# A change to a kernel

A Trainium2 kernel in raw Bass. Each change is traced through the code before it is run; then its result is given, and at the end why.

## The inputs

From the reference program:

~~~python
D_MODEL = 1024
BATCH = 1
SEQ = 128
DEPTH = 2
DEC_BATCH = 1
DEC_SEQ = 256
PAST_LEN = 128
GRID_W = 64
HEAD_DIM = 64
A_HEADS = 4
A_KV = 2
WINDOW = 128
B_HEADS = 4
B_KV = 2
Q_BLOCK = 128
ROPE_THETA = 10000.0
ROPE_QUARTER = HEAD_DIM // 4
SSM_HEADS = 8
SSM_HEAD_DIM = 64
D_SSM = SSM_HEADS * SSM_HEAD_DIM
SSM_GROUPS = 2
SSM_STATE = 64
CONV_W = 3
CHUNK = 128
XBC_DIM = D_SSM + 2 * SSM_GROUPS * SSM_STATE
D_MIX = A_HEADS * HEAD_DIM + B_HEADS * HEAD_DIM + D_SSM
IN_SIZES = (A_HEADS * HEAD_DIM, A_KV * HEAD_DIM, A_KV * HEAD_DIM,
            B_HEADS * HEAD_DIM, B_KV * HEAD_DIM, B_KV * HEAD_DIM,
            D_SSM, XBC_DIM, 2 * SSM_HEADS)
D_IN = (A_HEADS + 2 * A_KV + B_HEADS + 2 * B_KV) * HEAD_DIM + D_SSM + XBC_DIM + 2 * SSM_HEADS
N_EGROUPS = 4
EXPERTS_PER_GROUP = 4
N_EXPERTS = N_EGROUPS * EXPERTS_PER_GROUP
TOP_K_IN_GROUP = 2
D_EXPERT = 256
EPS = 1e-6
kernel_name = 'hymba_prefix_diffusion_step'
f32 = jnp.float32
~~~

The reference program's inputs, by name, type and shape:

~~~text
x_prompt: float32 [1, 128, 1024]
x_sample: float32 [1, 256, 1024]
cache_a_k: float32 [1, 2, 128, 2, 64]
cache_a_v: float32 [1, 2, 128, 2, 64]
cache_b_k: float32 [1, 2, 128, 2, 64]
cache_b_v: float32 [1, 2, 128, 2, 64]
state_ssm_fwd: float32 [1, 2, 8, 64, 64]
state_ssm_bwd: float32 [1, 2, 8, 64, 64]
c: float32 [1, 1024]
c_ctx: float32 [1024]
norm1_g: float32 [2, 1024]
norm2_g: float32 [2, 1024]
final_norm_g: float32 [1024]
w_ada: float32 [2, 1024, 6144]
b_ada: float32 [2, 6144]
w_in: float32 [2, 1024, 2320]
a_sink: float32 [2, 4]
q_norm_g: float32 [2, 64]
k_norm_g: float32 [2, 64]
conv_w: float32 [2, 3, 768]
conv_b: float32 [2, 768]
dt_bias: float32 [2, 2, 8]
a_log: float32 [2, 2, 8]
d_skip: float32 [2, 8]
ssm_norm_g: float32 [2, 512]
w_out: float32 [2, 1024, 1024]
w_router_group: float32 [2, 1024, 4]
b_router_group: float32 [2, 4]
w_router_expert: float32 [2, 1024, 16]
b_router_expert: float32 [2, 16]
w_gate: float32 [2, 16, 1024, 256]
w_up: float32 [2, 16, 1024, 256]
w_down: float32 [2, 16, 256, 1024]
~~~

## The kernel

This version passes the check below. Parts that the changes do not touch are left out, as marked.

~~~python
from contextlib import ExitStack
import numpy as np
import concourse.bass as bass
from concourse import mybir
from concourse.alu_op_type import AluOpType as ALU
ACT = mybir.ActivationFunctionType
F32 = mybir.dt.float32
F32R = mybir.dt.float32r
BF16 = mybir.dt.bfloat16
I32 = mybir.dt.int32
AX = mybir.AxisListType
P = 128
DEPTH, D, SEQ, DEC = 2, 1024, 128, 256
KD = D // P
TILES = (SEQ + DEC) // P
TOK = TILES * P
HD = 64
NH, NKV = 4, 2
SH, SG, DS = 8, 2, 512
XBC, DT = 768, 16
DT_PAD = 32
D_IN = 2320
OFF_B, OFF_Z, OFF_XBC, OFF_DT = 512, 1024, 1536, 2304
NG, EPG, FE = 4, 4, 256
NE = NG * EPG
EPS = 1e-6
SCALE = HD ** -0.5
# ... lines 28 to 33 left out
PARTS = 6
# ... lines 35 to 39 left out
N_PROW = 92
T_DTB, T_AL, T_DSK, T_SINK, T_BG, T_BE, T_GQK = 0, 16, 32, 40, 44, 48, 64
N_TAB = T_GQK + 6 * HD
# ... lines 43 to 45 left out
R_PICK = R_EIGHT + DT
N_PCOL = R_PICK + 2 * (NG + NE)
AT_TAB = 0
AT_WR = AT_TAB + DEPTH * N_TAB
# ... lines 50 to 65 left out
    key = np.arange(DEC)[None, :]
# ... lines 67 to 90 left out
def parameters(i):
    t = np.zeros((P, N_PARAMS), np.float32)
    tab = t[:, AT_TAB:AT_WR].reshape(P, DEPTH, N_TAB)
# ... lines 94 to 98 left out
        for name, at in (("dt_bias", T_DTB), ("a_log", T_AL), ("d_skip", T_DSK), ("a_sink", T_SINK),
                         ("b_router_group", T_BG), ("b_router_expert", T_BE)):
# ... lines 101 to 114 left out
BLOCKS = [(m, t) for m in range(TILES) for t in range(2)]
HEADS = [(m, t, kv, i) for m, t in BLOCKS for i in range(2) for kv in range(NKV)]
PAIRS = len(HEADS) // 2
# ... lines 118 to 167 left out
def layer_steps(l):
# ... lines 169 to 182 left out
    at = heads.index(("scores", 2))
    heads[at:at] = [("ssm_off", 1)]
    at = heads.index(("scores", 3))
    heads[at:at] = [("ssm_off", 2)]
    at = heads.index(("scale", PAIRS - 1)) + 1
    heads[at:at] = [("wsplit", 0)]
    at = heads.index(("scores", 2))
# ... lines 190 to 209 left out
    at = experts.index(("combine",))
    experts[at:at] = ahead[4:]
    if ahead:
        at = experts.index(("weights", 0))
        experts[at:at] = [("ada_turn", l + 1, 0)]
    if l + 1 in ROUNDED:
        at = experts.index(("turn_hid", 0, NE - 1))
# ... lines 217 to 219 left out
def build(nc, a, a_out):
# ... lines 221 to 263 left out
        return key[0] in ("w_hi", "h_hi")
# ... lines 265 to 269 left out
    for n, key in enumerate(pieces):
        if key in late:
# ... lines 272 to 279 left out
        if key in held_by:
# ... lines 281 to 283 left out
        elif key in [("ada", x, 1, k) for x in ROUNDED for k in (2, 3)]:
# ... lines 285 to 294 left out
        for n, key in enumerate(more_pieces):
            key = (key[0], l, *key[1:])
            place[key], in_slot[key] = more_slots[n % len(more_slots)], n // len(more_slots) + 1
    with ExitStack() as ctx:
        def sb(name, shape, dt=F32, c=ctx):
            return c.enter_context(nc.sbuf_tensor(name, shape, dt))[:]
# ... lines 301 to 307 left out
                n[0] += 1
                return n[0]
            return more
        xT = sb("xT", [P, KD, TOK])
# ... lines 312 to 318 stand in the diff
            ring_r = sb("ring_r", [P, RING, PIECE], F32R, c=shared)
        with ExitStack() as shared:
            sb("ring_front", [P, KD * TOK + H_AT * PIECE], c=shared)
            hT_hi = sb("hT_hi", [P, KD, TOK], F32R, c=shared)
# ... lines 323 to 328 left out
        tab = par[:, AT_TAB:AT_WR].rearrange("p (l n) -> p l n", l=DEPTH)
# ... lines 330 to 337 left out
        amul = sb("amul", [P, DEPTH, 2, KD, 2])
        eps_col = sb("eps_col", [P, 1])
        sides = sb("sides", [P, 2, P], F32R)
        ones = sb("ones", [P, P])
# ... lines 342 to 348 stand in the diff
        def c_(name, n=P):
            return const[:, C_AT[name]:C_AT[name] + n]
        mix = ExitStack()
        with mix:
            row = sb("row", [P, TILES, 1024], c=mix)
            with ExitStack() as after_gate:
                m_hi = sb("m_hi", [P, 4, TOK], F32R, c=after_gate)
            z = sb("z", [P, TILES, DS], c=mix)
            with ExitStack() as after_scan:
                o_lo = sb("o_lo", [P, 4, TOK], F32R, c=after_scan)
            xbc = sb("xbc", [P, 6, TOK], c=mix)
            with ExitStack() as after_scores:
                o_hi = sb("o_hi", [P, 4, TOK], F32R, c=after_scores)
            with ExitStack() as ahead_of_qk:
                w_hi0 = sb("w_hi0", [P, PIECE], F32R, c=ahead_of_qk)
            qkT = sb("qkT", [P, 6, TOK], c=mix)
            with ExitStack() as ahead_of_state:
# ... lines 366 to 373 left out
            dtd = sb("dtd", [P, TILES, SH], c=mix)
            skip = sb("skip", [P, TILES, SH], c=mix)
            cbd = sb("cbd", [P, 32], c=mix)[:, 0:2]
            with ExitStack() as shared_late:
                pT = sb("pT", [P, 2, NKV, 3, 2, P], c=shared_late)
                oT = sb("oT", [P, 4, TOK], c=shared_late)
            with ExitStack() as ahead_of_masks:
                h_f = sb("h_f", [P, KD, TOK], c=ahead_of_masks)
            ud = sb("ud", [P, 2, 2, SH, P], F32R, c=mix)
            da_hi = sb("da_hi", [P, TILES, DT], F32R, c=mix)
            da_lo = sb("da_lo", [P, TILES, DT], c=mix)
            mm = sb("mm", [P, SH, P], c=mix)
            cbw = sb("cbw", [P, SH, P], c=mix)
            hin = sb("hin", [P, 2, 2 * P], c=mix)
            tmp = sb("tmp", [P, 3, DS], c=mix)
            stout = sb("stout", [P, 2, 4, HD], c=mix)
            dts = sb("dts", [P, TILES, DT], c=mix)
# ... lines 391 to 399 stand in the diff
        with moe:
            splits.append(sb("split2", [P, 2, PIECE], F32R, c=moe))
            h_hi = sb("h_hi", [P, TILES, KD, P], F32R, c=moe)
            h_lo = sb("h_lo", [P, TILES, KD, P], F32R, c=moe)
            sel = sb("sel", [P, TILES, NG, P], F32R, c=moe)
            with ExitStack() as ahead_of_gather:
# ... lines 406 to 408 left out
            with ExitStack() as ahead_of_gather:
# ... lines 410 to 444 left out
        const_in, pcol_in, par_in = (sem(n) for n in ("const_in", "pcol_in", "par_in"))
        x_in = [sem(f"x_in{half}") for half in range(2)]
        dve_step, act_step, pool_step = (sem(n) for n in ("dve_step", "act_step", "pool_step"))
# ... lines 448 to 450 left out
        setup_act, setup_dve = sem("setup_act"), sem("setup_dve")
        sig, per = {}, {}
        dve_steps, act_steps, pool_steps = counter(), counter(), counter()
# ... lines 454 to 460 stand in the diff
        more_full = [[sem(f"more{l}_bank{b}_full") for b in range(7)] for l in range(DEPTH)]
        more_read = [[sem(f"more{l}_bank{b}_read") for b in range(8)] for l in range(DEPTH)]
        more_ring = [{b: sem(f"more{l}_ring{b}_full") for b in more_slots} for l in range(DEPTH)]
        more_units = [sem(f"more{l}_units_spent") for l in range(DEPTH)]
        more_sig = [{n: sem(f"more{l}_{n}") for n in ("sel", "sgl", "yhi", "whi", "wlo", "hthi", "sq", "fold")} for l in range(DEPTH)]
# ... lines 466 to 470 left out
        more_fills, more_reads = [[0] * 8 for _ in range(DEPTH)], [[0] * 8 for _ in range(DEPTH)]
        more_units_count = [counter() for _ in range(DEPTH)]
# ... lines 473 to 478 left out
        def fill(key, b=None):
# ... lines 480 to 492 left out
        def bank(key):
            return psum[:, uses[key][0], :]
        def filled(key):
            return full_sem(key), 1
        def full(key):
            return full_sem(key), uses[key][1]
        def was_read(key):
            return read_sem(key), 1
# ... lines 501 to 523 left out
        def in_hi(l, name):
            return sig["in_hi"], per["in_hi"] * l + IN_HI[l][name]
        def in_lo(l, name):
# ... lines 527 to 556 left out
        def _(pe):
            ident = c_("ident")
            def ada(l, t, k):
# ... lines 560 to 568 left out
                if k == KD - 1:
                    last.then_inc(*filled(key))
# ... lines 571 to 573 left out
            def ada_turn(l, t):
# ... lines 575 to 578 left out
                last.then_inc(*filled(("adaT", l, t)))
            def keep(key, n, b):
                pe.wait_ge(*fill(key, b))
                for i in range(n):
                    last = pe.matmul(bank(key), ident_b, mask_b.rearrange("p b k -> p (b k)"), start=True, stop=True,
                                     skip_group_check=True)
                    if i == n - 2:
                        last.then_inc(*filled(key))
                last.then_inc(*was_read(key))
            def sums(l, n):
# ... lines 589 to 596 left out
                last.then_inc(*filled(key))
# ... lines 598 to 600 left out
            def first(j):
# ... lines 602 to 609 left out
                last.then_inc(*filled(key))
                used_with(key, key)
            def first_turn(j):
# ... lines 613 to 615 left out
                for i in range(2):
                    last = pe.matmul(psum[:, 7, 2 * i:2 * i + 2], ada_rows[:, i * P:(i + 1) * P], pcol[:, R_QUADS:R_QUADS + 2],
                                     start=True, stop=True, skip_group_check=True)
                last.then_inc(*filled(key))
# ... lines 620 to 622 left out
            def dt_rows(l):
                pe.wait_ge(*taken(("dtT", l)))
                pe.wait_ge(*fill(("dt", l), uses["dtT", l][0]))
                dst = bank(("dt", l))[:, TOK:TOK + TILES * DT]
                for m in range(TILES):
# ... lines 628 to 633 stand in the diff
                pe.wait_ge(sig["shift_wr"], per["shift_wr"] * l + 1)
                pe.wait_ge(*fill(key, 5))
                dst = bank(key)
                pe.matmul(dst[:, 0:n], ones, shift_sum.rearrange("p j n -> p (j n)"), start=True, stop=True, skip_group_check=True)
                for j in range(2):
                    last = pe.transpose(dst[0:96, (1 + j) * P:(2 + j) * P], shift_in[:, j, :].bitcast(F32), ident)
                last.then_inc(*filled(key))
            def router(l, c):
# ... lines 642 to 646 left out
                pe.matmul(dst[:, 0:TOK], wr_x[:, c, :, :].rearrange("p b n -> p (b n)"), x_hi[:, c % 2, :], start=(c == 0),
                          stop=(c == KD - 1), skip_group_check=True)
                last = pe.matmul(dst[0:64, 0:TOK], wr_x[:, c, 0:2, :].rearrange("p b n -> p (b n)"), x_lo[:, c % 2, :], start=False,
                                 stop=(c == KD - 1), skip_group_check=True)
                last.then_inc(*(filled(key) if c == KD - 1 else (sig["routed"], 1)))
            def moe(l, kind, arg):
                if kind == "weights":
# ... lines 654 to 663 left out
                    last.then_inc(*filled(("cwT", l, p)))
                    for g in range(NG):
# ... lines 666 to 669 left out
                        last.then_inc(*filled(("selT", l, p, g)))
# ... lines 671 to 676 left out
                    last.then_inc(*filled(("cwg", l, p)))
                elif kind == "gather":
# ... lines 679 to 681 left out
                    for n in range(KD * arg[1], KD * (arg[1] + 1)):
# ... lines 683 to 697 left out
                        last.then_inc(*filled(("xg", l, p, t, i)))
# ... lines 699 to 771 left out
            for l in range(DEPTH):
                for step in STEPS[l]:
# ... lines 774 to 782 left out
                    elif kind == "xbc":
# ... lines 784 to 786 left out
                        for i in range(KD // 2):
# ... lines 788 to 792 left out
                            for kk in range(2):
# ... lines 794 to 807 left out
                                if k % 4 == 3:
                                    for q in range(4):
                                        at = k - 3 + q
# ... lines 811 to 879 left out
                    elif kind == "turn_qk":
# ... lines 881 to 884 left out
                        for t in range(2):
                            pe.wait_ge(*fill(("qkT", l, m, t)))
                            dst = bank(("qkT", l, m, t))
                            for i in range(3):
                                at = t * OFF_B + i * P
                                last = pe.transpose(dst[:, i * P:(i + 1) * P], row[:, m, at:at + P], ident)
                            last.then_inc(*filled(("qkT", l, m, t)))
                    elif kind == "ssm_in":
# ... lines 893 to 903 left out
                        for g in range(2):
# ... lines 905 to 909 left out
                            last.then_inc(*filled(("bg1" if g else "bg", l, m)))
                        if m == 0:
# ... lines 912 to 919 left out
                            last.then_inc(*filled(("cum", l)))
                    elif kind == "seg":
# ... lines 922 to 924 left out
                        for g in range(2):
                            pe.wait_ge(*fill(("seg", l, m, g)))
# ... lines 927 to 932 left out
                            last.then_inc(*filled(("seg", l, m, g)))
                    elif kind == "ssm_y":
                        m = arg[0]
                        for g in range(2):
                            pe.wait_ge(*taken(("seg", l, m, g)))
# ... lines 938 to 945 left out
                        last.then_inc(*filled(("ydiag", l, m)))
# ... lines 947 to 962 left out
                        last.then_inc(*filled(("state", l, m)))
                    elif kind == "ssm_off":
# ... lines 965 to 967 left out
                        for g in range(2):
# ... lines 969 to 974 left out
                                                 src[g * 64:g * 64 + 64, :], start=True, stop=True)
                            last.then_inc(*filled(("yoff", l, m, g)))
                    elif kind == "scores":
# ... lines 978 to 983 stand in the diff
                                    pe.wait_ge(*taken(("qkT", l, mq, tq)))
                        m, t, _, i = HEADS[2 * v]
                        for kv in range(NKV):
                            pe.wait_ge(*fill(("scores", l, 2 * v + kv)))
                        dsts = [bank(("scores", l, 2 * v + kv)) for kv in range(NKV)]
                        half = [slice(kv * 64, kv * 64 + 64) for kv in range(NKV)]
                        keys = slice(0, P) if m == 0 else slice(P, TOK)
                        width = P if m == 0 else DEC
# ... lines 992 to 999 stand in the diff
                                                 ckT[half[kv], l, t, :], start=False, stop=True,
                                                 skip_group_check=True)
                                if t == 1:
                                    last.then_inc(*filled(("scores", l, 2 * v + kv)))
# ... lines 1004 to 1012 stand in the diff
                        for u in (2 * v, 2 * v + 1):
# ... lines 1014 to 1020 stand in the diff
                        m, t = BLOCKS[b]
                        for u in range(4 * b, 4 * b + 4):
                            pe.wait_ge(*taken(("turn", l, u)))
                        pe.wait_ge(*fill(("values", l, b)))
                        dst = bank(("values", l, b))
                        chunks = 1 if m == 0 else 3
                        for c in range(chunks):
                            for kv in range(NKV):
                                at = t * OFF_B + 384 + kv * HD
                                v = row[:, 0 if m == 0 else 1 + c, at:at + HD] if c < 2 else \
                                    cv[:, l, t, kv * HD:(kv + 1) * HD]
                                last = pe.matmul(dst[kv * 64:kv * 64 + 64, 0:2 * P], v,
                                                 pT[:, b % 2, kv, c, :, :].rearrange("p i q -> p (i q)"),
                                                 start=(c == 0), stop=(c == chunks - 1))
                        last.then_inc(*filled(("values", l, b)))
                    elif kind == "turn_mix":
                        pe.wait_ge(sig["yn"], per["yn"] * l + 1)
                        for c in range(4, KD):
                            pe.wait_ge(*fill(("mix", l, c)))
# ... lines 1040 to 1042 left out
                            last.then_inc(*filled(("mix", l, c)))
                    elif kind == "wout":
                        for n, (half, part) in enumerate(OUT_UNITS):
                            pe.wait_ge(sig["mlo"], per["mlo"] * l + n + 1)
                            if half == 0:
                                if part:
                                    for k in range(4, KD):
                                        pe.wait_ge(*taken(("mix", l, k)))
                                else:
                                    pe.wait_ge(sig["olo"], per["olo"] * l + 1)
                            hi, lo = out_parts(n)
                            a_hi, a_lo = (m_hi, m_lo) if part else (o_hi, o_lo)
                            for c in range(4 * half, 4 * half + 4):
# ... lines 1056 to 1064 left out
                                if not part:
                                    last.then_inc(*filled(("wout", l, c)))
# ... lines 1067 to 1084 left out
                    elif kind == "hshift":
# ... lines 1086 to 1088 left out
                        pe.matmul(bank(("hrow", l, m, half)), std_r[0:96, m * P:(m + 1) * P],
                                  blk[0:96, 1 if m else 0, 4 * half:4 * half + 4, :].rearrange("p c n -> p (c n)"), start=False,
                                  stop=True, skip_group_check=True).then_inc(*filled(("hrow", l, m, half)))
# ... lines 1092 to 1099 left out
                    elif kind == "logits":
# ... lines 1101 to 1104 left out
                        for m in range(TILES):
                            at = R_PICK + (n if m else 0)
# ... lines 1107 to 1140 left out
        def _(sp):
# ... lines 1142 to 1144 left out
            def load(key):
                dst = slot(key)
                kind, l, at = key[0], key[1], key[2:]
# ... lines 1148 to 1214 left out
        def _(act):
# ... lines 1216 to 1250 left out
            def masked_rest(m):
                for d, tri in enumerate(("incl_f", "incl_b")):
                    for h in range(SH):
                        ins = act.activation(ud[:, 1, d, h, :], c_(tri), ACT.Copy,
                                             scale=da_lo[:, m, SH * d + h:SH * d + h + 1])
# ... lines 1256 to 1286 left out
            def norm(l, n):
# ... lines 1288 to 1300 left out
                for c in range(KD):
                    act.wait_ge(sig["hx"], per["hx"] * (l - 1) + (1, 2, 3, 3, 4, 4, 4, 4)[c])
                    for j, part in ((0, slice(0, P)), (1, slice(P, TOK))):
                        ins = act.activation(hT_hi[:, c, part], hT[:, c, part], ACT.Identity, scale=amul[:, l, 0, c, j:j + 1],
                                             bias=mods[:, l, SH1 + c, j:j + 1])
# ... lines 1306 to 1363 left out
            for l in range(DEPTH):
                for step in STEPS[l]:
# ... lines 1366 to 1399 left out
                    elif kind == "h_split":
# ... lines 1401 to 1406 left out
                        act.copy(hT_hi[:, part, :], hT[:, part, :]).then_inc(sig["in_hi"], 1)
                    elif kind == "xbc":
                        if l == 0:
                            act.wait_ge(par_in, 16)
                            act.activation(a_exp, tab[:, :, T_AL:T_AL + DT], ACT.Exp).then_inc(setup_act, 1)
                        def middle_tap(c):
# ... lines 1413 to 1416 left out
                            act.activation(xbc[:, c, :], bank(key)[:, 0:TOK], ACT.Identity, scale=cw, bias=cb).then_inc(sig["conv"], 1)
# ... lines 1418 to 1423 left out
                        act.activation(dtw[:, 2, :], dtw[:, 1, :], ACT.Ln, bias=one_col).then_inc(sig["dt_r"], 1)
# ... lines 1425 to 1438 left out
                    elif kind == "rows":
# ... lines 1440 to 1446 left out
                        if g == 2:
                            act.copy(z[:, m, :], src).then_inc(*was_read(key))
                            continue
                        act.copy(row[:, m, g * 512:g * 512 + 256].rearrange("p (b a d) -> p a b d", a=2, b=2),
                                 src[:, 0:256].rearrange("p (a b d) -> p a b d", a=2, b=2))
                        act.copy(row[:, m, g * 512 + 256:(g + 1) * 512], src[:, 256:512]).then_inc(*was_read(key))
                    elif kind == "prep":
                        m = arg[0]
                        act.wait_ge(sig["bss"], per["bss"] * l + m + 1)
                        act.activation(nrm[:, 8:14], nrm[:, 0:6], ACT.Ln, bias=eps_col, scale=1.0 / HD).then_inc(act_step, 1)
                        act.wait_ge(act_step, act_steps())
                        act.activation(nrm[:, 16:22], nrm[:, 8:14], ACT.Exp, scale=-0.5).then_inc(sig["brs"], 1)
                    elif kind == "turn_qk":
                        m = arg[0]
                        for t in range(2):
# ... lines 1462 to 1468 stand in the diff
                        act.wait_ge(*full(key))
                        src = bank(key)
                        if m:
                            act.wait_ge(sig["xd"], per["xd"] * l + m)
                            act.wait_ge(*full(("ydiag", l, m - 1)))
                        act.copy(xs, src).then_inc(*was_read(key))
                        if m:
                            act.wait_ge(*taken(("seg", l, m - 1, 1)))
                        else:
# ... lines 1478 to 1480 left out
                            act.activation(ex.rearrange("p k d m h -> p (k d m h)"), src, ACT.Exp).then_inc(*was_read(key))
                        act.wait_ge(sig["dtd"], per["dtd"] * l + 1)
                        for h in range(SH):
                            ins = act.activation(cbw[:, h, :], c_("incl_f"), ACT.Identity, scale=dtd[:, m, h:h + 1],
                                                 bias=dts[:, m, SH + h:SH + h + 1])
                        ins.then_inc(sig["wb"], 1)
                    elif kind == "seg":
                        m = arg[0]
                        for g in range(2):
                            act.wait_ge(*full(("seg", l, m, g)))
                            src = bank(("seg", l, m, g))
                            act.activation(src, src, ACT.Exp).then_inc(sig["seg"], 1)
                    elif kind == "ssm_y":
                        if arg[0] == 0:
# ... lines 1495 to 1497 left out
                            act.copy(stout.rearrange("p a b n -> p (a b n)"), src).then_inc(*was_read(key))
                    elif kind == "silu_z":
                        for m in range(TILES):
                            act.wait_ge(*taken(("row", l, m, 2)))
                        act.activation(z, z, ACT.Silu).then_inc(sig["zs"], 1)
                        act.preload_act_table_set("natural_log_exp_and_others")
# ... lines 1504 to 1510 stand in the diff
                            act.wait_ge(*full(key))
# ... lines 1512 to 1522 stand in the diff
                            m, _, kv, i = HEADS[u]
                            b, chunks = u // 4, 1 if m == 0 else 3
                            key = ("turn", l, u)
# ... lines 1526 to 1529 left out
                            act.copy(pT[:, b % 2, kv, 0:chunks, i, :],
                                     src[:, 0:chunks * P].rearrange("p (c k) -> p c k", k=P)).then_inc(*was_read(key))
                    elif kind == "gate_norm":
                        act.wait_ge(sig["yz"], per["yz"] * l + 1)
                        for m in range(TILES):
                            ins = act.activation(tmp[:, m, :], y[:, m, :], ACT.Square, accum_out=nrm[:, 24 + m:25 + m])
                        ins.then_inc(act_step, 1)
                        act.wait_ge(act_step, act_steps())
                        act.activation(nrm[:, 27:30], nrm[:, 24:27], ACT.Ln, bias=eps_col, scale=1.0 / DS).then_inc(act_step, 1)
                        act.wait_ge(act_step, act_steps())
                        act.activation(nrm[:, 27:30], nrm[:, 27:30], ACT.Exp, scale=-0.5).then_inc(sig["yrs"], 1)
                    elif kind == "turn_mix":
                        for c in range(4, KD):
# ... lines 1543 to 1546 left out
                            act.activation(m_hi[:, c - 4, :], src[:, 0:TOK], ACT.Copy, scale=g).then_inc(sig["mixhi"], 1)
                    elif kind == "wsplit":
                        if arg[0]:
                            for b in range(len(BLOCKS)):
                                act.wait_ge(*taken(("values", l, b)))
                            act.copy(o_hi, oT).then_inc(sig["ohi"], 1)
# ... lines 1553 to 1557 left out
                    elif kind == "token":
                        key = ("token", l)
                        act.wait_ge(*full(key))
                        act.copy(rtok, bank(key)[:, 0:TILES]).then_inc(*was_read(key))
                    elif kind == "shares":
                        act.wait_ge(sig["top"], per["top"] * l + 1)
                        act.activation(rt[:, 2, :, :], rt[:, 2, :, :], ACT.Exp).then_inc(sig["shares"], 1)
# ... lines 1565 to 1571 left out
                    elif kind == "combine":
                        act.wait_ge(sig["top"], per["top"] * l + 2)
                        act.activation(rt[:, 3, :, 0:1], rt[:, 3, :, 0:1], ACT.Exp).then_inc(sig["shares"], 1)
# ... lines 1575 to 1589 left out
        def _(dve):
            tt, ts, stt = dve.tensor_tensor, dve.tensor_scalar, dve.scalar_tensor_tensor
            dve.memset(eps_col, EPS)
            dve.memset(one_col, 1.0)
            dve.memset(ones, 1.0).then_inc(setup_dve, 1)
# ... lines 1595 to 1597 left out
            ts(small[:, 0:16], small[:, 0:16], 1.0, None, ALU.add).then_inc(dve_step, 1)
# ... lines 1599 to 1603 left out
            def ada(l, t):
# ... lines 1605 to 1607 left out
                bias = pcol[:, l * N_PROW + R_BADA + 16 * t:l * N_PROW + R_BADA + 16 * (t + 1)]
# ... lines 1609 to 1628 left out
            def first(j):
# ... lines 1630 to 1632 left out
                bias = pcol[:, R_BADA:R_BADA + 2 * KD].rearrange("p (i c) -> p c i", i=2)[:, j, :]
                mod = mods[:, 0, 0:2 * KD, :].rearrange("p (i c) j -> p c i j", i=2)[:, j, :, :]
                tt(mod, src, bias.unsqueeze(2).to_broadcast((P, 2, 2)), ALU.add).then_inc(*was_read(key))
# ... lines 1636 to 1639 left out
            def norm(l, n):
# ... lines 1641 to 1643 left out
                else:
                    dve.wait_ge(sig["rstd"], l + 1 - sum(1 for x in ROUNDED if x < l))
# ... lines 1646 to 1655 left out
                def parts_of(c):
# ... lines 1657 to 1663 left out
                    tt(hT_lo[:, c, :], h_f[:, c, :], hT_hi[:, c, :].bitcast(F32), ALU.subtract).then_inc(sig["hx_lo"], 1)
# ... lines 1665 to 1679 left out
                for c0, c1 in ((0, 1), (1, KD)):
# ... lines 1681 to 1687 left out
                    for c in range(c0, c1):
                        first(c)
                        for j, part in ((0, slice(0, P)), (1, slice(P, TOK))):
                            ins = ts(hT[:, c, part], hT[:, c, part], amul[:, l, n, c, j:j + 1],
                                     mods[:, l, SH1 + c, j:j + 1], ALU.mult, ALU.add)
# ... lines 1693 to 1698 left out
            def tables():
                dve.wait_ge(const_in, 16)
                dve.tensor_copy(ident_b, c_("ident"))
                dve.tensor_copy(sides[:, 0, :], c_("after"))
                dve.tensor_copy(sides[:, 1, :], c_("before"))
# ... lines 1704 to 1711 stand in the diff
                tt(lo, slot(("wout", l, n)), hi.bitcast(F32), ALU.subtract).then_inc(sig["mlo"], 1)
            def split_win(l, p):
                dve.wait_ge(*in_hi(l, f"w{p}"))
                tt(win_lo(l, p), slot(("win", l, p)), win_hi(l, p).bitcast(F32), ALU.subtract).then_inc(sig["in_lo"], 1)
            def x_rest_split(l, i):
                dve.wait_ge(*wx("wx_hi", l, i))
                tt(x_lo_of(l, i), x_of(l, i), wx_hi[:, i % 2, :, :].bitcast(F32), ALU.subtract).then_inc(sig["wx_lo"], 1)
            def split_h(l, i, c0, c1):
                dve.wait_ge(*in_hi(l, f"h{i}"))
                tt(hT_lo[:, c0:c1, :], hT[:, c0:c1, :], hT_hi[:, c0:c1, :].bitcast(F32), ALU.subtract).then_inc(sig["in_lo"], 1)
            def residual(key, c, l, gate):
                dve.wait_ge(*full(key))
                src = bank(key)
                for j, part in ((0, slice(0, P)), (1, slice(P, TOK))):
                    ins = stt(xT[:, c, part], src[:, part], mods[:, l, gate + c, j:j + 1], xT[:, c, part],
                              ALU.mult, ALU.add)
# ... lines 1728 to 1730 left out
            def x_rest(l, c):
# ... lines 1732 to 1734 left out
                tt(x_lo[:, c % 2, :], xT[:, c, :], x_hi[:, c % 2, :].bitcast(F32), ALU.subtract).then_inc(sig["rests"], 1)
            def shift_parts(l):
# ... lines 1737 to 1740 left out
                bias = tab[:, l, T_BG:T_BG + n]
# ... lines 1742 to 1763 left out
            def first_of(out, eq, scratch, mi):
                iota4 = c_("iota", 4).unsqueeze(1).to_broadcast((P, TILES, 4))
                stt(scratch, eq, -100.0, iota4, ALU.mult, ALU.add).then_inc(dve_step, 1)
                dve.wait_ge(dve_step, dve_steps())
                dve.tensor_reduce(mi, scratch, AX.X, ALU.min).then_inc(dve_step, 1)
# ... lines 1769 to 1823 left out
            for l in range(DEPTH):
                for step in STEPS[l]:
# ... lines 1826 to 1847 left out
                    elif kind == "xbc":
# ... lines 1849 to 1869 left out
                        bias = tab[:, l, T_DTB:T_DTB + DT].unsqueeze(1).to_broadcast((P, TILES, DT))
# ... lines 1871 to 1928 left out
                    elif kind == "ssm_in":
# ... lines 1930 to 1938 left out
                        for g in range(2):
                            ins = stt(tmp[:, g, 0:P], both[g][:, P:2 * P], 1.0, c_("ident"), ALU.mult, ALU.mult,
                                      accum_out=cbd[:, g:g + 1])
# ... lines 1942 to 1947 left out
                        ins.then_inc(sig["skip"], 1)
                        dve.wait_ge(sig["wb"], per["wb"] * l + m + 1)
# ... lines 1950 to 1955 left out
                    elif kind == "seg":
# ... lines 1957 to 1959 left out
                        for g in range(2):
                            key = ("seg", l, m, g)
                            dve.wait_ge(sig["seg"], per["seg"] * l + 2 * m + g + 1)
                            src = psum[:, uses[key][0], :].rearrange("p (h t) -> p h t", h=4)
                            tt(mm[:, 4 * g:4 * g + 4, :], src, cbw[:, 4 * g:4 * g + 4, :], ALU.mult).then_inc(*was_read(key))
                    elif kind == "ssm_y":
# ... lines 1966 to 1970 left out
                        tt(y[:, m, :], src, yx, ALU.add).then_inc(*was_read(key))
                        if m:
# ... lines 1973 to 1985 left out
                            tt(hin[:, d, :], src[:, 0:256], hin[:, d, :], ALU.add).then_inc(*was_read(key))
                    elif kind == "ssm_off":
# ... lines 1988 to 1997 left out
                        dve.wait_ge(*taken(("yoff", l, m, 1)))
                        ym = y[:, m, :].rearrange("p (g n) -> p g n", g=2)
                        for d in range(2):
                            tt(ym, ym, tmp[:, 0:2, d * 256:(d + 1) * 256], ALU.add).then_inc(dve_step, 1)
# ... lines 2002 to 2040 stand in the diff
                        m, t = BLOCKS[b]
                        key = ("values", l, b)
                        dve.wait_ge(*full(key))
# ... lines 2044 to 2046 left out
                    elif kind == "wsplit":
                        if arg[0]:
                            dve.wait_ge(sig["ohi"], per["ohi"] * l + 1)
                            tt(o_lo, oT, o_hi.bitcast(F32), ALU.subtract).then_inc(sig["olo"], 1)
                        out_lo(l, arg[0])
                    elif kind == "turn_mix":
                        for c in range(4, KD):
                            key = ("mix", l, c)
                            dve.wait_ge(sig["mixhi"], per["mixhi"] * l + c - 3)
                            dve.wait_ge(*full(key))
                            g = pcol[:, l * N_PROW + R_SG + c - 4:l * N_PROW + R_SG + c - 3]
                            stt(m_lo[:, c - 4, :], bank(key)[:, 0:TOK], g, m_hi[:, c - 4, :].bitcast(F32),
                                ALU.mult, ALU.subtract).then_inc(*was_read(key))
                    elif kind == "gate":
                        dve.wait_ge(sig["zs"], per["zs"] * l + 1)
# ... lines 2062 to 2064 left out
                        if m == TILES - 1:
                            ins.then_inc(sig["yz"], 1)
                    elif kind == "gate_scale":
                        dve.wait_ge(sig["yrs"], per["yrs"] * l + 1)
                        for m in range(TILES):
                            ins = ts(y[:, m, :], y[:, m, :], nrm[:, 27 + m:28 + m], None, ALU.mult)
                        ins.then_inc(sig["yn"], 1)
                    elif kind == "wout":
                        dve.wait_ge(sig["olo"], per["olo"] * l + 1)
# ... lines 2074 to 2091 left out
                        dve.tensor_reduce(shift_sum, shift_wr, AX.X, ALU.add).then_inc(sig["shift_wr"], 1)
# ... lines 2093 to 2105 left out
                    elif kind == "raw":
# ... lines 2107 to 2112 left out
                        tt(std_r[64:96, :], std[64:96, :], std_r[64:96, :].bitcast(F32), ALU.subtract).then_inc(sig["rests"], 1)
# ... lines 2114 to 2220 left out
        def _(pool):
# ... lines 2222 to 2286 left out
~~~

## The check

Each version is built for the chip and then run in the instruction-level simulator with its race detector on. The run must end, and the outputs must be finite and agree with the reference within bounds. A version can fail by a data race, a semaphore race, a deadlock, NaN or inf, wrong values, a read of memory that it has not written, or a refusal by the build. The simulator fills memory that was never written with NaN and refuses most reads of bytes that still belong to an earlier tile.

## Change 1, to the kernel above

~~~diff
--- before.py
+++ after.py
@@ -312,7 +312,8 @@
         wx_hi = sb("wx_hi", [P, 2, 2, XBC], F32R)
         rstd = sb("rstd", [P, TOK])
         with ExitStack() as shared:
-            hT = sb("hT", [P, KD, TOK], c=shared)
+            h_space = sb("hT", [P, KD * TOK + 16], c=shared)
+            hT = h_space[:, 0:KD * TOK].rearrange("p (c t) -> p c t", c=KD)
             ring = sb("ring", [P, RING, PIECE], c=shared)
         with ExitStack() as shared:
             hT_lo = sb("hT_lo", [P, KD, TOK], F32R, c=shared)
@@ -342,7 +343,6 @@
         one_col = sb("one_col", [P, 1])
         ident_b = sb("ident_b", [P, P], BF16)
         mask_b = sb("mask_b", [P, 2, DEC], BF16)
-        nsink = sb("nsink", [P, DEPTH, NH])
         a_exp = sb("a_exp", [P, DEPTH, DT])
         small = sb("small", [P, 32])
         flag = sb("flag", [P, 24], I32)[:, 0:DEPTH]
@@ -391,9 +391,11 @@
             dav = sb("dav", [P, TILES, DT], c=mix)
             dtw = sb("dtw", [P, 6, TILES * DT], c=mix)
             ex = sb("ex", [P, 3, 2, TILES, SH], c=mix)
-            att = sb("att", [P, 6, len(HEADS)], c=mix)
+            att = sb("att", [P, 3, len(HEADS)], c=mix)
             nrm = sb("nrm", [P, 32], c=mix)
-            probs = hT
+            def probs(u, a, b):
+                at = u % 8 * TOK + min(u % 8, 4)
+                return h_space[:, at + a:at + b]
             yx = sb("yx", [P, DS], c=mix)
             sq = row.rearrange("p m n -> p (m n)").rearrange("p (c t) -> p c t", c=KD)
         moe = ExitStack()
@@ -454,7 +456,7 @@
         for name, n in (
                 ("sq", 2 * KD), ("fold", 2), ("rstd", 1), ("h", KD), ("hx", 4), ("hx_hi", KD), ("hx_lo", KD), ("wx_hi", KD // 2), ("wx_lo", KD // 2), ("wx_spent", 1), ("shift_wr", 1), ("scaled", 2 * KD), ("roots", 2), ("rests", KD + 1), ("routed", KD - 1), ("conv", 6), ("xbc_silu", 6), ("dt_na", 1), ("dt_u", 1),
                 ("dt_r", 1), ("da", 1), ("bss", 3), ("brs", 3), ("prep", 3), ("ud", 3), ("ud_lo", 3), ("da_lo", 1), ("xd", 3), ("yx", 3),
-                ("mhi", 4), ("mlo", 4), ("mixhi", 4), ("ohi", 1), ("olo", 1), ("wb", 3), ("dtd", 1), ("skip", 3), ("seg", 6), ("in_hi", PARTS + 2), ("in_lo", PARTS + 3), ("zs", 1), ("nb", PAIRS), ("es", PAIRS // 2), ("pn", PAIRS), ("yz", 1), ("yrs", 1), ("yn", 1),
+                ("mhi", 4), ("mlo", 4), ("mixhi", 4), ("ohi", 1), ("olo", 1), ("wb", 3), ("dtd", 1), ("skip", 3), ("seg", 6), ("in_hi", PARTS + 2), ("in_lo", PARTS + 3), ("zs", 1), ("nb", PAIRS), ("pn", PAIRS), ("yz", 1), ("yrs", 1), ("yn", 1),
                 ("flag", 1), ("top", 2), ("shares", 2), ("chosen", 2), ("hhi", 6),
                 ("sel", TILES), ("sgl", NE), ("yhi", 2 * NG), ("whi", 3 * NE), ("wlo", 3 * NE), ("hthi", NE)):
             sig[name], per[name] = sem(name), n
@@ -628,6 +630,12 @@
                     last = pe.matmul(dst[:, m * DT:(m + 1) * DT], tmp[:, 0, m * P:(m + 1) * P], pcol[:, R_EIGHT:R_EIGHT + DT],
                                      start=True, stop=True, skip_group_check=True)
                 last.then_inc(*filled(("dt", l)))
+            def sink(l, v, kv):
+                m, _, _, i = HEADS[2 * v]
+                w = P if m == 0 else TOK
+                at = T_SINK + 2 * kv + i
+                return pe.matmul(bank(("scores", l, 2 * v + kv))[:, w:w + 1], ones[0:1, :], tab[0:1, l, at:at + 1], start=False,
+                                 stop=True, skip_group_check=True)
             def shift(l):
                 key = ("shift", l)
                 n = 2 * (NG + NE)
@@ -978,6 +986,7 @@
                         v = arg[0]
                         if v == 0:
                             pe.wait_ge(setup_dve, 2)
+                            pe.wait_ge(par_in, 16)
                         if v in (0, 4):
                             for mq in (0,) if v == 0 else (1, 2):
                                 for tq in range(2):
@@ -992,8 +1001,11 @@
                         for kv in range(NKV):
                             last = pe.matmul(dsts[kv][:, 0:width], qkT[half[kv], 3 * t + i, m * P:(m + 1) * P],
                                              qkT[half[kv], 3 * t + 2, keys], start=True, stop=True)
-                            if m == 0:
+                            if m == 0 and t == 1:
                                 last.then_inc(*filled(("scores", l, 2 * v + kv)))
+                        if m == 0 and t == 0:
+                            for kv in range(NKV):
+                                sink(l, v, kv).then_inc(*filled(("scores", l, 2 * v + kv)))
                         if m:
                             for kv in range(NKV):
                                 last = pe.matmul(dsts[kv][:, DEC:TOK], qkT[half[kv], 3 * t + i, m * P:(m + 1) * P],
@@ -1004,9 +1016,10 @@
                             if t == 0:
                                 other = slice((2 - m) * P, (3 - m) * P)
                                 for kv in range(NKV):
-                                    last = pe.matmul(dsts[kv][:, other], ident_b, mask_b[:, m - 1, other], start=False,
-                                                     stop=True, skip_group_check=True)
-                                    last.then_inc(*filled(("scores", l, 2 * v + kv)))
+                                    pe.matmul(dsts[kv][:, other], ident_b, mask_b[:, m - 1, other], start=False,
+                                              stop=True, skip_group_check=True)
+                                for kv in range(NKV):
+                                    sink(l, v, kv).then_inc(*filled(("scores", l, 2 * v + kv)))
                     elif kind == "turn":
                         v = arg[0]
                         pe.wait_ge(sig["pn"], per["pn"] * l + v + 1)
@@ -1014,7 +1027,7 @@
                             pe.wait_ge(*fill(("turn", l, u)))
                             dst = bank(("turn", l, u))
                             for c in range(1 if HEADS[u][0] == 0 else 3):
-                                last = pe.transpose(dst[:, c * P:(c + 1) * P], probs[:, u % 8, c * P:(c + 1) * P], ident)
+                                last = pe.transpose(dst[:, c * P:(c + 1) * P], probs(u, c * P, (c + 1) * P), ident)
                             last.then_inc(*filled(("turn", l, u)))
                     elif kind == "values":
                         b = arg[0]
@@ -1462,7 +1475,8 @@
                             key = ("qkT", l, m, t)
                             act.wait_ge(*full(key))
                             src = bank(key)[:, 0:3 * P].rearrange("p (c t) -> p c t", c=3)
-                            act.copy(qkT[:, 3 * t:3 * t + 3, m * P:(m + 1) * P], src).then_inc(*was_read(key))
+                            act.activation(qkT[:, 3 * t:3 * t + 2, m * P:(m + 1) * P], src[:, 0:2, :], ACT.Copy, scale=SCALE)
+                            act.copy(qkT[:, 3 * t + 2, m * P:(m + 1) * P], src[:, 2, :]).then_inc(*was_read(key))
                     elif kind == "ssm_in":
                         m = arg[0]
                         key = ("xs", l, m)
@@ -1504,7 +1518,7 @@
                     elif kind == "scores":
                         v = arg[0]
                         m, t = HEADS[2 * v][0:2]
-                        w = P if m == 0 else TOK
+                        w = (P if m == 0 else TOK) + (t == 0)
                         act.wait_ge(sig["nb"], per["nb"] * l + v + 1)
                         for u in (2 * v, 2 * v + 1):
                             key = ("scores", l, u)
@@ -1512,11 +1526,8 @@
                             src = bank(key)
                             if u >= 8:
                                 act.wait_ge(*full(("turn", l, u - 8)))
-                            act.activation(probs[:, u % 8, 0:w], src[:, 0:w], ACT.Exp, bias=att[:, 1, u:u + 1],
-                                           scale=SCALE, accum_out=att[:, 2, u:u + 1]).then_inc(*was_read(key))
-                        if t == 0:
-                            act.activation(att[:, 3, 2 * v:2 * v + 2], att[:, 3, 2 * v:2 * v + 2], ACT.Exp)\
-                                .then_inc(sig["es"], 1)
+                            act.activation(probs(u, 0, w), src[:, 0:w], ACT.Exp, bias=att[:, 0, u:u + 1],
+                                           accum_out=att[:, 1, u:u + 1]).then_inc(*was_read(key))
                     elif kind == "turn":
                         v = arg[0]
                         for u in (2 * v, 2 * v + 1):
@@ -1704,8 +1715,6 @@
                 dve.tensor_copy(mask_b, const[:, C_MASK:C_MASK + 2 * DEC].rearrange("p (b k) -> p b k", b=2))\
                     .then_inc(setup_dve, 1)
                 dve.wait_ge(par_in, 16)
-                ts(nsink, tab[:, :, T_SINK:T_SINK + NH], -1.0, None, ALU.mult).then_inc(dve_step, 1)
-                dve.wait_ge(dve_step, dve_steps())
             def out_lo(l, n):
                 dve.wait_ge(sig["mhi"], per["mhi"] * l + n + 1)
                 hi, lo = splits[out_split(n)][:, 0, :], splits[out_split(n)][:, 1, :]
@@ -2002,39 +2011,24 @@
                             dve.wait_ge(dve_step, dve_steps())
                     elif kind == "scores":
                         v = arg[0]
-                        m, t, _, i = HEADS[2 * v]
-                        two = slice(2 * v, 2 * v + 2)
+                        m, t = HEADS[2 * v][0:2]
+                        w = (P if m == 0 else TOK) + (t == 0)
                         for u in (2 * v, 2 * v + 1):
                             dve.wait_ge(*full(("scores", l, u)))
                             src = bank(("scores", l, u))
-                            ins = dve.tensor_reduce(att[:, 0, u:u + 1], src[:, 0:P if m == 0 else TOK], AX.X, ALU.max,
-                                                    negate=True)
-                        ins.then_inc(dve_step, 1)
-                        dve.wait_ge(dve_step, dve_steps())
-                        if t == 0:
-                            sink = nsink[:, l, :].rearrange("p (v i) -> p i v", i=2)[:, i, :]
-                            stt(att[:, 1, two], att[:, 0, two], SCALE, sink, ALU.mult, ALU.min).then_inc(dve_step, 1)
-                            dve.wait_ge(dve_step, dve_steps())
-                            tt(att[:, 3, two], att[:, 1, two], sink, ALU.subtract).then_inc(sig["nb"], 1)
-                        else:
-                            ts(att[:, 1, two], att[:, 0, two], SCALE, None, ALU.mult).then_inc(sig["nb"], 1)
+                            ins = dve.tensor_reduce(att[:, 0, u:u + 1], src[:, 0:w], AX.X, ALU.max, negate=True)
+                        ins.then_inc(sig["nb"], 1)
                     elif kind == "scale":
                         v = arg[0]
-                        m, t = HEADS[2 * v][0:2]
+                        m = HEADS[2 * v][0]
                         two = slice(2 * v, 2 * v + 2)
                         w = P if m == 0 else TOK
                         for u in (2 * v, 2 * v + 1):
                             dve.wait_ge(*taken(("scores", l, u)))
-                        den = att[:, 2, two]
-                        if t == 0:
-                            dve.wait_ge(sig["es"], per["es"] * l + sum(1 for x in range(v + 1) if HEADS[2 * x][1] == 0))
-                            tt(att[:, 4, two], den, att[:, 3, two], ALU.add).then_inc(dve_step, 1)
-                            dve.wait_ge(dve_step, dve_steps())
-                            den = att[:, 4, two]
-                        dve.reciprocal(att[:, 5, two], den).then_inc(dve_step, 1)
+                        dve.reciprocal(att[:, 2, two], att[:, 1, two]).then_inc(dve_step, 1)
                         dve.wait_ge(dve_step, dve_steps())
                         for u in (2 * v, 2 * v + 1):
-                            ins = ts(probs[:, u % 8, 0:w], probs[:, u % 8, 0:w], att[:, 5, u:u + 1], None, ALU.mult)
+                            ins = ts(probs(u, 0, w), probs(u, 0, w), att[:, 2, u:u + 1], None, ALU.mult)
                         ins.then_inc(sig["pn"], 1)
                     elif kind == "values":
                         b = arg[0]
~~~

### Trace

1. The hunks, in order.
 - `hT` becomes a view of `h_space`, `KD * TOK + 16` floats; `ring` is allocated after it in the same stack.
 - `nsink` goes.
 - `att` shrinks from 6 to 3 rows; `probs` becomes a function over `h_space`.
 - Semaphore `es` goes.
 - New `sink` helper: a one-row matmul into column `w` of the score bank.
 - PE scores: a `par_in` wait, sink matmuls for t == 0, moved increments.
 - PE turn: reads `probs(u, ...)`.
 - ACT turn_qk: q is scaled by `SCALE`, k copied.
 - ACT scores: width gains one column for t == 0; bias is `att[:, 0]`, accumulator `att[:, 1]`.
 - DVE tables: the `nsink` op and its wait go.
 - DVE scores and scale: shorter, `nb` now on the reduce.

2. Softmax algebra. The old bias was min(-max·SCALE, -sink) and the denominator added exp(sink - max). Now q carries SCALE, so the bank holds scaled scores, and column `w` holds the sink. The maximum over `w + 1` columns gives the same bias, and `accum_out` over `w + 1` columns gives the same denominator. The index `T_SINK + 2 * kv + i` equals the old `(v i)` index with v = kv. The mask is no longer multiplied by 0.125, so it only suppresses more strongly. The cached `ckT` is on the k side and needs no scale. Values agree.

3. Does turn_qk scale the right chunks? Scores use `qkT[.., 3 * t + i, ..]` with i in 0..1 as q and `3 * t + 2` as k. The new activation covers `3*t:3*t+2`, and the copy takes chunk 2. The increment sits on the second ACT instruction, and the ACT queue is strict FIFO. Closed.

4. Does column `w` accumulate onto something stale? For m == 0 the q·k matmul has `start=True`, clearing the bits of the whole 2 KiB bank on all four quadrants. Column 128 therefore has a clear bit and the sink overwrites. For m > 0 the matmul over `0:width` clears likewise, `DEC:TOK` is written next, the masks touch columns below 384, and column 384 is still clear. It lies inside 512. By the Trainium skill's PSUM rules the sink value lands alone. The operands `ones[0:1, :]` and `tab[0:1, ...]` are both F32 at partition 0, K = 1, N = 1; `ones` is covered by `setup_dve` 2 and `tab` by the new `par_in` wait.

5. Row tiles. For m == 0, kv = 1 the q·k matmul uses rows 64 to 127 into bank B, and after it the sink from row 0 writes bank B too. The Trainium skill's PSUM page says different row tiles may not access one bank at the same time and that software must order them. Between them stands only the kv = 0 sink, with no semaphore wait. For m > 0 the full-row `ident_b` matmul stands between. Whether the two overlap for m == 0, or whether the simulator looks, is not shown: a possible conflict.

6. `probs` offsets. `at = u % 8 * TOK + min(u % 8, 4)`. u%8 = 0 gives 0, 1 gives 385, 3 gives 1155, 4 gives 1540, 7 gives 2692. Slots 0 to 3 are t == 0 (HEADS goes four per block) and need up to 385 columns; 1155 + 385 = 1540 meets slot 4. Slot 7 ends at 3076, below 3088. No overlap. Reuse at u >= 8 is guarded by `act.wait_ge(*full(("turn", l, u - 8)))`.

7. Waits on DVE. The reduce now carries `nb`; the ACT Exp waits `nb` before reading `att[:, 0]`. The scale step waits `taken` of both scores, which the Exp increments, before reading `att[:, 1]`; the reciprocal and its `dve_step` wait remain before the multiply. `es` loses both its increment and its wait. In `tables` the op and its wait leave as a pair, and `dve_steps()` is a running counter, so counts stay level. The score keys still get one `filled` each: m == 0 t == 0 by the sink, t == 1 as before, m > 0 by the sink or the `t == 1` line.

8. The padding of `h_space`. The block reads `with ExitStack() as shared:` `hT`, `ring`; then a second block allocates `hT_lo = [P, KD, TOK]` and `ring_r = [P, RING, PIECE]`; a third allocates `ring_front` of `KD * TOK + H_AT * PIECE` and then `hT_hi`. Leaving each stack returns the bytes, so the three blocks start at one base. Before the change `ring` started at float 3072, as did `ring_r`, and `hT_hi` at 3072 + H_AT·PIECE, exactly ring slot H_AT. The formula in `ring_front` fixes this intent.

9. After the change `ring` starts at float 3088, while `ring_r` still starts at 3072 and `hT_hi` at 3072 + H_AT·PIECE. Is `hT_lo`, `ring_r` or `ring_front` padded too? The diff holds no such hunk. So every slot s of `ring_r` covers the last 16 floats of `ring` slot s - 1 and misses the last 16 of slot s. `hT_hi` likewise begins 16 floats inside `ring` slot H_AT - 1.

10. Who uses these? `act.copy(hT_hi[:, part, :], hT[:, part, :])` and the norm's activations write `hT_hi`, and PE reads it. `sp` loads pieces with `dst = slot(key)`. The slot bookkeeping (`place`, `in_slot`, `late`, `held_by`) goes by whole slots, so it orders `hT_hi` with pieces in slot H_AT and up, not with slot H_AT - 1. A load or read of slot H_AT - 1 thus meets the `hT_hi` write in 64 bytes per partition with no wait meant for it. A low part kept in `ring_r` slot s similarly overwrites the tail of slot s - 1. The bodies of `slot`, `win_lo` and the value of H_AT are left out; a zero H_AT would put the `hT_hi` overlap into the pad only.

11. Does the pad break the tensors that follow? What reserves the region afterwards is in omitted lines 323 to 328. If it is the old total, the last 64 bytes of `ring` would also overlap the next tensor. That is not decided by printed lines.

12. Weighing. The arithmetic, accumulator bits, slots and waits of the softmax rewrite hold. The weak place is the 64-byte shift of `ring` against `ring_r` and `hT_hi`, whose orderings are kept per slot. Neighbouring slots are filled by DMA and read by PE on their own schedule, so unordered accesses to the same bytes should be reported before any wrong value is compared; wrong values are the second candidate, and the row-tile conflict of step 5 falls under the same heading as the first. The forecast is a data race, with doubt left by the unseen slot code.

Verdict before the run: it fails with a data race (chance of passing: 27 in 100).

### Result

The version failed with a data race.

~~~text
RaceCondition: Single-core race (core 0)
WRITE(ring_r) without proper synchronization with prior op READ(ring) which is PE instruction #120, but this WRITE is only synchronized with PE instructions through #109.
Prior Instruction I-223 :  PE Matmult out=[dt.float32@psum_set+396800:[[4096, 32], [1, 256]]] in=[dt.float32@ring_set+12032:[[16384, 128], [1, 256]], dt.float32@silu_c_set+224:[[256, 128], [1, 32]]] start_tensor_calc=False stop_tensor_calc=True tile_size=(128, 32) tile_position=(0, 96)  update:S[bank7_full]++1
Current Instruction I-12026 : DVE TensorTensor wait:S[in_hi]>=1 out=[dt.float32r@ring_r_set+12288:[[16384, 128], [1, 2048]]] in=[dt.float32@ring_set+12288:[[16384, 128], [1, 2048]], dt.float32@w_hi0_set:[[2048, 128], [1, 2048]]] op=AluOpType.subtract  update:S[in_lo]++1
~~~

## Trying a fix

Step 9 found it: only `ring` moved by 16 floats. The PE matmult reads `ring_set+12032`, 256 floats ending slot 5; the DVE subtract writes `ring_r_set+12288`, slot 6, whose first 16 floats now lie on that tail. The repair must realign `ring`, `ring_r` and `hT_hi`.

~~~diff
--- before.py
+++ after.py
@@ -313,6 +313,8 @@
         rstd = sb("rstd", [P, TOK])
         with ExitStack() as shared:
-            h_space = sb("hT", [P, KD * TOK + 16], c=shared)
-            hT = h_space[:, 0:KD * TOK].rearrange("p (c t) -> p c t", c=KD)
+            h_space = sb("h_space", [P, KD * TOK + 8], c=shared)
+        sb("h_pad", [P, 8])
+        with ExitStack() as shared:
+            hT = sb("hT", [P, KD, TOK], c=shared)
             ring = sb("ring", [P, RING, PIECE], c=shared)
         with ExitStack() as shared:
~~~

`h_space` overlays `h_pad` and `hT`, and its 3080 floats hold the 3076 that `probs` needs without reaching `ring`. `hT_lo`, `ring_r` and `hT_hi` regain their old places against `ring`, and no later reservation has to grow. The pad equals the 8 floats of `nsink`, so space should hold. Left are allocator rounding, a left-out line that uses `hT`, and the row tiles of step 5, hidden until now. Passing is likelier than not. Chance of passing: 80 in 100.

The patched version passed the check.

The pass bears out the overlap that step 9 found: with `hT` back at 3072 floats and the probabilities reaching back over `h_pad`, the reported pair no longer shares bytes. It is a cure, adds no wait and keeps the softmax rewrite; the patched version was not run on a chip. It gives up 8 floats per partition. Padding `hT_lo` and `ring_front` too would also align the views, if the left-out lines reserve enough.

## Why change 1 failed

Views that overlay one base must keep the same start for slots that are meant to coincide, or the accesses that newly overlap need an order of their own, because a wait kept for one slot need not cover the accesses to its neighbour. The shifted overlap follows from the allocations in the code, and the message shows that the two accesses had no order; that the waits are kept per slot is inferred, since the slot bookkeeping is left out.

Before the change both rings started at float 3072, so the write to slot 6 began exactly where slot 5 ended.

On a chip DVE could overwrite weights before PE reads them (not run); the Trainium skill's overview calls unsynchronised access to the same memory a real hazard.

The trace in hindsight. Step 9 decided it, though its "every slot s" is false for s = 0, where `ring_r` covers the 16-float pad and no earlier `ring` slot. Step 10 rested on left-out slot bookkeeping; the result confirms its `ring_r` case. Its `hT_hi` case and step 11's reserve doubt stay open for the failing version. Step 5's row-tile suspicion concerns lines that the repair leaves alone, so the patched version has them too; its pass settles nothing about the chip.

To carry over. When a buffer in one of several overlaid allocation stacks grows, recompute the start of every later view in each stack; views meant to coincide slot by slot must shift together, or the accesses that newly overlap need an order of their own, since even 64 bytes can put a write into a neighbouring slot that its waits do not cover.
